# A change to a kernel

A Trainium2 kernel in Tile. Each change is traced through the code before it is run; then its result is given, and at the end why.

## The inputs

From the reference program:

~~~python
D_MODEL = 1024
BATCH = 1
SEQ = 256
DEPTH = 1
HEAD_DIM = 64
ATTN_HEADS = 8
ATTN_WIDTH = ATTN_HEADS * HEAD_DIM
MOBA_BLOCK = 256
MOBA_TOPK = 3
Q_CHUNK = 32
ROPE_THETA = 10000.0
RWKV_HEADS = 8
RWKV_WIDTH = RWKV_HEADS * HEAD_DIM
DECAY_LORA = 64
AAA_LORA = 64
GATE_LORA = 160
GN_EPS = 64e-5
N_EXPERTS = 32
TOP_K = 4
D_EXPERT = 1024
SWIGLU_ALPHA = 1.702
SWIGLU_LIMIT = 7.0
EXPERT_BLOCK = 128
LN_EPS = 1e-5
DEEPNORM_ALPHA = (2 * DEPTH) ** 0.25
DEEPNORM_BETA = (8 * DEPTH) ** -0.25
OFF_R = 0
OFF_K = OFF_R + RWKV_WIDTH
OFF_V = OFF_K + RWKV_WIDTH
OFF_WD = OFF_V + RWKV_WIDTH
OFF_AD = OFF_WD + DECAY_LORA
OFF_GD = OFF_AD + AAA_LORA
SHIFT_COLS = OFF_GD + GATE_LORA
OFF_Q = SHIFT_COLS
OFF_AK = OFF_Q + ATTN_WIDTH
OFF_AV = OFF_AK + ATTN_WIDTH
OFF_GATE_A = OFF_AV + ATTN_WIDTH
OFF_GATE_R = OFF_GATE_A + D_MODEL
IN_COLS = OFF_GATE_R + D_MODEL
kernel_name = 'hybrid_moba_rwkv7_moe_deepnorm'
_drawn_inputs = setup_inputs
def setup_inputs(seed: int = 0) -> dict:
    key = jax.random.key(seed)
    ks = iter(jax.random.split(key, 40))
    nrm = lambda shape, scale: jax.random.normal(next(ks), shape, jnp.float32) * scale
    L, D, E, F = DEPTH, D_MODEL, N_EXPERTS, D_EXPERT
    return {
        'x': nrm((BATCH, SEQ, D), 1.0),
        'w_in': nrm((L, D, IN_COLS), D ** -0.5),
        'mu_shift': jax.random.uniform(next(ks), (L, SHIFT_COLS), jnp.float32),
        'w0': nrm((L, RWKV_WIDTH), 0.5),
        'w_decay_up': nrm((L, DECAY_LORA, RWKV_WIDTH), DECAY_LORA ** -0.5),
        'a0': nrm((L, RWKV_WIDTH), 0.1),
        'w_aaa_up': nrm((L, AAA_LORA, RWKV_WIDTH), AAA_LORA ** -0.5),
        'w_gate_up': nrm((L, GATE_LORA, RWKV_WIDTH), GATE_LORA ** -0.5),
        'k_k': 0.85 + nrm((L, RWKV_WIDTH), 0.05),
        'k_a': 1.0 + nrm((L, RWKV_WIDTH), 0.05),
        'r_k': nrm((L, RWKV_HEADS, HEAD_DIM), 0.1),
        'lnx_g': 1.0 + nrm((L, RWKV_WIDTH), 0.02),
        'lnx_b': nrm((L, RWKV_WIDTH), 0.02),
        'w_attn_br': nrm((L, ATTN_WIDTH, D), ATTN_WIDTH ** -0.5),
        'w_rwkv_br': nrm((L, RWKV_WIDTH, D), RWKV_WIDTH ** -0.5),
        'w_out': nrm((L, D, D), D ** -0.5 * DEEPNORM_BETA),
        'ln1_g': 1.0 + nrm((L, D), 0.02),
        'ln1_b': nrm((L, D), 0.02),
        'w_router': nrm((L, D, E), D ** -0.5),
        'b_router': nrm((L, E), 0.01),
        'w1': nrm((L, E, D, 2 * F), D ** -0.5),
        'b1': nrm((L, E, 2 * F), 0.01),
        'w2': nrm((L, E, F, D), F ** -0.5 * DEEPNORM_BETA),
        'b2': nrm((L, E, D), 0.01),
        'ln2_g': 1.0 + nrm((L, D), 0.02),
        'ln2_b': nrm((L, D), 0.02),
    }
def setup_inputs(seed=0):
    import zlib
    import numpy as np
    out = dict(_drawn_inputs(seed))
    spreads = {}
    factors = {'a0': 3.574,
     'k_k': 7.028,
     'k_a': 3.564,
     'lnx_g': 5.051,
     'lnx_b': 8.0,
     'b_router': 3.182,
     'b1': 8.0,
     'b2': 8.0,
     'ln2_g': 2.851,
     'ln2_b': 2.807}
    for name, (base, spread) in spreads.items():
        noise = np.random.default_rng([zlib.crc32(name.encode()), seed]).standard_normal(out[name].shape)
        drawn = base * np.exp(spread * noise) if base else spread * noise
        out[name] = __import__('jax').numpy.asarray(drawn.astype(out[name].dtype))
    for name, factor in factors.items():
        out[name] = (out[name] * factor).astype(out[name].dtype)
    return out
~~~

## The kernel

This version passes the check below. Parts that the changes do not touch are left out, as marked.

~~~python
import math
from contextlib import ExitStack
import numpy as np
import concourse.bass as bass
import concourse.tile as tile
from concourse import mybir
from concourse._compat import with_exitstack
FT = mybir.dt.float32
FR = mybir.dt.float32r
I32 = mybir.dt.int32
AF = mybir.ActivationFunctionType
OP = mybir.AluOpType
AX = mybir.AxisListType
T = 256
D = 1024
NH = 8
E = 32
F = 1024
CAP = 64
ALPHA = 2.0 ** 0.25
LN_EPS = 1e-5
GN_EPS = 64e-5
KAPPA = math.exp(-0.5)
BIG = 1e30
PRIORITY = {'s13': 142, 'gup': -149, 'sm0': -27, 's2': 52, 'bon': 135, 'gn1': -513, 'at': 395, 'qk2': 143, 's3': 251,
# ... lines 26 to 29 left out
ON_POOL = {6: (0,), 4: (0, 1), 2: (), 21: (0, 1), 14: (0, 1), 8: (0,), 15: (), 1: ()}
P_MU, P_OM, P_W0, P_A0, P_KK, P_KA, P_RK, P_LG, P_LB, P_OKA, P_G1, P_B1, P_AG1 = 0, 15, 30, 34, 38, 42, 46, 50, 54, 58, 62, 70, 78
A_ID, A_TRI, A_IOTA, A_ONE, A_N = 0, 128, 256, 320, 321
B_AM, B_BO, B_CM, B_COS, B_SIN, B_HS, B_HT, B_N = 0, 256, 384, 640, 768, 896, 928, 1440
# ... lines 34 to 58 left out
def hybrid_kernel(ctx, tc, xt_d, x_d, win_d, w0_d, ups_d, up2_d, par_d, cA_d, cB_d, wbr_d, wout_d,
                  rows_d, wr_d, br_d, w1_d, b1_d, w2_d, w2l_d, b2_d, out_d, dbg=None):
    nc = tc.nc
    slots = ctx.enter_context(tc.tile_pool(name="slots", bufs=1))
    misc = ctx.enter_context(tc.tile_pool(name="misc", bufs=1))
    work = ctx.enter_context(tc.tile_pool(name="work", bufs=2))
    psum = ctx.enter_context(tc.tile_pool(name="psum", bufs=1, space=bass.MemoryType.PSUM))
    dram = ctx.enter_context(tc.tile_pool(name="dram", bufs=1, space=bass.MemoryType.DRAM))
    V, A, PE, G = nc.vector, nc.scalar, nc.tensor, nc.gpsimd
    cnt = [0]
    def slot(i, shape, dt=FT):
        cnt[0] += 1
        return slots.tile([128] + shape, dt, name=f"s{i}_{cnt[0]}", tag=f"s{i}")
    def bank(i, shape=(512,)):
        cnt[0] += 1
        return psum.tile([128] + list(shape), FT, name=f"b{i}_{cnt[0]}", tag=f"b{i}")
    def dump(name, ap):
        if dbg is not None:
            dbg(name, ap)
    cur = ["", None]
    def sec(name):
        old = cur[0]
        if cur[1] is not None:
            cur[1].__exit__(None, None, None)
        off = PRIORITY.get(name, 0)
        cur[:] = name, tc.high_priority(offset=off) if off else None
        if off:
            cur[1].__enter__()
        return old
# ... lines 88 to 90 left out
    RAW, HL = {}, {}
    def load(n):
        if n >= len(chunks):
            return
        kind, i = chunks[n]
        RAW[n] = slot(raw_of.get(n, raws[n % 2]), [2048])
        src = (win_d if kind == "in" else wbr_d)[i]
        for c in (slice(0, 1024), slice(1024, 2048)) if n == 1 else (slice(0, 2048),):
            nc.sync.dma_start(RAW[n][:, c], src.rearrange("p a b -> p (a b)")[:, c])
    def split(n):
        if n >= len(chunks):
            return
        hi, lo = slot(hls[2 * n % 4], [2048], FR), slot(hls[2 * n % 4 + 1], [2048], FR)
# ... lines 104 to 111 left out
        load(n + 2)
    def mm3(ps, lhs, rhs, first, last):
        PE.matmul(ps, lhs[0], rhs[0], start=first, stop=False)
        PE.matmul(ps, lhs[0], rhs[1], start=False, stop=False)
        PE.matmul(ps, lhs[1], rhs[0], start=False, stop=last)
# ... lines 117 to 121 left out
    par = misc.tile([128, 94], FT, name="par")
# ... lines 123 to 137 left out
    cA = misc.tile([128, A_N], FT, name="cA")
# ... lines 139 to 145 left out
    wr = misc.tile([128, 8, E], FT, name="wr")
    nc.sync.dma_start(wr, wr_d)
    brow = misc.tile([1, E], FT, name="brow")
    nc.sync.dma_start(brow, br_d)
    ident = cA[:, A_ID:A_ID + 128]
    bones = cB[:, B_BO:B_BO + 128]
# ... lines 152 to 156 left out
    def pc(c):
        return par[:, c:c + 1]
    V.tensor_scalar(par[:, P_OM:P_OM + 15], par[:, P_MU:P_MU + 15], -1.0, 1.0, op0=OP.mult, op1=OP.add)
    V.tensor_scalar(par[:, P_OKA:P_OKA + 4], par[:, P_KA:P_KA + 4], -1.0, 1.0, op0=OP.mult, op1=OP.add)
    eps = misc.tile([128, 2], FT, name="eps")
# ... lines 162 to 165 left out
    G.memset(smask.rearrange("p (c i) -> p c i", i=64)[:, :, 0:1], 0.0)
    def proj_fm(ps, n, c0):
        for kt in range(8):
            mm3(ps, [w[:, kt, c0:c0 + 128] for w in HL[n]], (xh[:, kt], xl[:, kt]), kt == 0, kt == 7)
    def shift(dst, ps, mc, m=128):
        A.activation(dst, ps, AF.Copy, scale=par[:m, P_OM + mc:P_OM + mc + 1])
        V.scalar_tensor_tensor(dst[:, 1:T], ps[:, 0:T - 1], par[:m, P_MU + mc:P_MU + mc + 1], dst[:, 1:T],
                               op0=OP.mult, op1=OP.add)
# ... lines 174 to 177 left out
    for kt in range(8):
        for tt in range(2):
# ... lines 180 to 185 left out
        for tt in range(2):
# ... lines 187 to 204 left out
    KS = slot(13, [4, 4, 2, 64])
    sqk = KS.rearrange("p f c x i -> p (f c x i)")[:, 0:1024].rearrange("p (f t) -> p f t", f=4)
    fl = "p f t -> p (f t)"
    def proj_chunk(n, b, dst, f0, mc):
        split(n + 1)
        ps = bank(b, (2, T))
        for h in range(2):
            proj_fm(ps[:, h], n, 128 * h)
            shift(dst[:, f0 + h], ps[:, h], mc + h)
# ... lines 214 to 240 left out
    A.activation(einc.rearrange(fl), sg.rearrange(fl), AF.Exp, scale=-KAPPA)
    A.activation(eneg.rearrange(fl), sg.rearrange(fl), AF.Exp, scale=KAPPA)
# ... lines 243 to 252 left out
        ps = bank(3 + f2, (2, T))
# ... lines 254 to 260 left out
    V.tensor_tensor(k, k, sqk, op=OP.mult)
# ... lines 262 to 271 left out
    KR = slot(8, [4, 4, 2, 64])
# ... lines 273 to 277 left out
    eC = misc.tile([128, 4, 4], FT, name="eC")
    A.copy(eC, einc.rearrange(ch, i=64)[:, :, :, 63])
# ... lines 280 to 283 left out
    for kt in range(8):
        PE.matmul(pd, pc(P_B1 + kt).to_broadcast([128, 128]), wr[:, kt], start=kt == 0, stop=False)
    PE.matmul(pd, cA[0:1, A_ONE:A_ONE + 1].to_broadcast([1, 128]), brow, start=False, stop=True)
    lgb = misc.tile([128, E], FT, name="lgb")
    V.tensor_copy(lgb, pd)
    V.tensor_tensor(wr, wr, par[:, P_G1:P_G1 + 8, None].to_broadcast([128, 8, E]), op=OP.mult)
    for kt in range(8):
        PE.matmul(pm, ones, wr[:, kt], start=kt == 0, stop=kt == 7)
    mean = misc.tile([128, E], FT, name="mean")
# ... lines 293 to 309 left out
    AT = [slot(11, [2, 8, 2, 64]), slot(12, [2, 8, 2, 64])]
    nblk = dram.tile([4, 32, 2, 8, 32], FT, name="nblk")
    for c in range(4):
        tt, pr = divmod(c, 2)
# ... lines 314 to 327 left out
    NB, TB = blk[:64, 0], blk[:64, 1]
# ... lines 329 to 334 left out
    VU = slot(16, [4, 512])
    for tt in range(2):
        ps = bank(4 + tt)
# ... lines 338 to 341 left out
    KN = slot(9, [4, 512])
    for c in range(4):
        ps = bank(2 + c)
# ... lines 345 to 351 left out
        tt, pr = divmod(c, 2)
        hk, hn = slice(64 * pr, 64 * pr + 64), slice(64 - 64 * pr, 128 - 64 * pr)
        ps = bank(2 + c)
# ... lines 355 to 366 left out
    UB = NB
    V.tensor_copy(UB, TB.rearrange("q i k -> q k i"))
    tblk = dram.tile([2, 4, 16, 32, 32], FT, name="tblk")
    nc.scalar.dma_start(tblk[0].rearrange("g q i k -> (g q) i k"), TB)
    nc.scalar.dma_start(tblk[1].rearrange("g q i k -> (g q) i k"), UB)
    TU = slot(13, [2, 2, 8, 64])
# ... lines 373 to 384 left out
        lo, hi = slice(64 - 64 * pr, 96 - 64 * pr), slice(96 - 64 * pr, 128 - 64 * pr)
        for tt in range(2):
# ... lines 387 to 391 left out
        lo, hi = slice(64 - 64 * pr, 96 - 64 * pr), slice(96 - 64 * pr, 128 - 64 * pr)
        for tt in range(2):
# ... lines 394 to 402 left out
    gst = misc.tile([128, 2, 4, 8], FT, name="gst")
# ... lines 404 to 412 left out
    for c in range(4):
        sec("c%d" % c)
        tt, pr = divmod(c, 2)
        hk, hn = slice(64 * pr, 64 * pr + 64), slice(64 - 64 * pr, 128 - 64 * pr)
        H = Hs[c % 2]
        py = bank(3, (4, 128))
# ... lines 419 to 460 left out
        V.tensor_reduce(out=st[:, 0], in_=Yt, op=OP.add, axis=AX.X)
# ... lines 462 to 464 left out
        V.tensor_reduce(out=st[:, 1], in_=qt, op=OP.add, axis=AX.X)
# ... lines 466 to 468 left out
        ps = bank(4 + tt, (4, 128))
# ... lines 470 to 482 left out
    PT = s23[:, 0:1536].rearrange("p (f q) -> p f q", f=4)
# ... lines 484 to 487 left out
    def proj_tok(n, b):
        split(n + 1)
        ps = bank(b, (2, 256))
        for tt in range(2):
            tk = slice(128 * tt, 128 * tt + 128)
            for kt in range(8):
                mm3(ps[:, tt], (xh[:, kt, tk], xl[:, kt, tk]), [w[:, kt] for w in HL[n]], kt == 0, kt == 7)
        return ps
    for u in range(4):
        sec("qk%d" % u)
        which, half = divmod(u, 2)
        ps = proj_tok(7 + u, u % 2)
        for tt in range(2):
# ... lines 501 to 510 left out
        ps = proj_tok(11 + half, half)
# ... lines 512 to 515 left out
        ps = bank(6 + f % 2, (2, T))
# ... lines 517 to 521 left out
    def gate_chunk(j):
        dst = gA if j < 4 else gR
        split(14 + j)
        ps = bank(j % 2, (2, T))
        for h in range(2):
            proj_fm(ps[:, h], 13 + j, 128 * h)
        A.activation(dst[:, 2 * (j % 4):2 * (j % 4) + 2], ps, AF.Sigmoid)
    yAs = slot(13, [2, 4, T], FR)
    st = misc.tile([128, 4, 16], FT, name="smst", tag="smst")
    cm = cB[:, B_CM:B_CM + 256]
    for h in range(2):
        hp = slice(64 * h, 64 * h + 64)
        sec("sm%d" % h)
        P = slot(22, [4, 384])
# ... lines 536 to 546 left out
        V.tensor_reduce(out=mx[:, 0:4], in_=P[:, :, 0:128], op=OP.max, axis=AX.X)
        V.tensor_reduce(out=mx[:, 4:8], in_=P[:, :, 128:384], op=OP.max, axis=AX.X)
# ... lines 549 to 569 left out
        for f2 in range(2):
            pv = bank(6 + f2, (2, T))
            for ff in range(2):
                f = 2 * f2 + ff
                hv = slice(128 * f + 64 * h, 128 * f + 64 * h + 64)
                PE.matmul(pv[hp, ff], va_tok[:, 0, hv], PT[:, f, 0:256], start=True, stop=False)
                PE.matmul(pv[hp, ff, 128:256], va_tok[:, 1, hv], PT[:, f, 256:384], start=False, stop=True)
            A.copy(yAs[hp, 0, 2 * f2:2 * f2 + 2], pv[hp])
            V.tensor_tensor(yAs[hp, 1, 2 * f2:2 * f2 + 2], pv[hp], yAs[hp, 0, 2 * f2:2 * f2 + 2].bitcast(FT),
                            op=OP.subtract)
    free, late = [24, 19], ["acts", "Y2"]
    MW, MSLOT, LATE = {}, {}, {}
    ORD = [(e, i) for e in range(E - 2) for i in range(12)]
    ORD += [(e, i) for s in (range(8), range(8, 12)) for e in (E - 2, E - 1) for i in s]
    def mload():
        n = len(MW)
        if n >= 12 * E:
            return
        e, i = n_ = ORD[n]
        MSLOT[n_] = free.pop(0)
        last = n >= 12 * E - 4
        w = MW[n_] = slot(MSLOT[n_], [4, 512] if last else [2, 1024])
        src = w1_d[e, i] if i < 8 else w2l_d[i - 8] if last else w2_d[e, i - 8]
        src = src.rearrange("p (k n) -> p k n", n=512 if last else 1024)
        if last:
            for k in (slice(0, 2), slice(2, 3), slice(3, 4)) if n == 12 * E - 1 else (slice(0, 2), slice(2, 4)):
                nc.sync.dma_start(w[:, k], src[:, k])
        else:
            nc.sync.dma_start(w, src)
    def mfill(*more):
        free.extend(more)
        while free and len(MW) < 12 * E:
            mload()
    def mdone(n):
        if late:
            LATE[late.pop(0)] = MSLOT[n]
        else:
            free.append(MSLOT[n])
            mload()
    sec("")
    def wout_raw(n):
        RAW[n] = slot(raw_of[n], [2, 1024])
        nc.sync.dma_start(RAW[n], wout_d[256 * (n - 25):256 * (n - 24)].rearrange("(k p) n -> p k n", p=128))
    for n in (25, 26):
        wout_raw(n)
    mfill(1, 0, 22, 23, 21, 6, 7, 14, 17)
    for br, (ys_, gt) in enumerate(((yAs, gA), (yRs, gR))):
        for cc in range(2):
            n = 21 + 2 * br + cc
            sec("br%d" % (2 * br + cc))
            split(n + 1)
            if n == 22:
                mx = [slot(i, [2, 4, T], FR) for i in (13, 10)]
                xtok = slot(8, [2, D])
                nc.scalar.dma_start(xtok, x_d)
            for dd in range(2):
# ... lines 626 to 643 left out
    PIECES = (((0, 512), (512, 512)), ((0, 512), (512, 256), (768, 256)))
    def pout(tt, c0, m):
        return po[2 * tt + c0 // 512 if c0 % 512 == 0 else 4][:, 0:m]
    wos, NK = {}, 5
    def wout_mm(kt, tt, c0, m=512):
        tk, ns = slice(128 * tt, 128 * tt + 128), slice(c0, c0 + m)
        mm3(pout(tt, c0, m), [mx[kt // 4][:, x, kt % 4, tk] for x in range(2)], (wos[kt][:, 0, ns], wos[kt][:, 1, ns]), kt == 0, kt == 7)
    for kt in range(8):
# ... lines 652 to 655 left out
        if kt in (1, 3):
# ... lines 657 to 666 left out
    lst = misc.tile([128, 2, 28], FT, name="lst", tag="smst")
    rt = misc.tile([128, 7, 2, 36], FT, name="rt")
    lg, mr, sel, gate, posm = rt[:, 0], rt[:, 1], rt[:, 2, :, 0:E], rt[:, 3, :, 0:E], rt[:, 4, :, 0:E]
    m8, gs = rt[:, 5, :, 0:8], rt[:, 6, :, 0:3]
    G.memset(lg[:, :, E:36], -3e38)
    for tt in range(2):
# ... lines 673 to 675 left out
        for i, (c0, m) in enumerate(PIECES[tt]):
# ... lines 677 to 682 left out
            zT = misc.tile([128, 4, 128], FT, name="zT", tag="b1s")
# ... lines 684 to 692 left out
        V.bn_aggr(out=st[:, 24:26], in_=st[:, 0:24])
# ... lines 694 to 696 left out
        V.max(out=m8[:, tt], in_=lg[:, tt, 0:E])
        V.tensor_copy(gs[:, tt, 0:1], m8[:, tt, 0:1])
        V.memset(m8[:, tt, 4:8], -3e38)
        V.match_replace(out=mr[:, tt], in_to_replace=m8[:, tt], in_values=lg[:, tt], imm_value=3e38)
        V.tensor_scalar(sel[:, tt], mr[:, tt, 0:E], 1e38, None, op0=OP.is_ge)
        V.scalar_tensor_tensor(st[:, 27:28], st[:, 24:25], -1.0, st[:, 26:27], op0=OP.mult, op1=OP.mult)
        A.activation(z, z, AF.Identity, scale=st[:, 26:27], bias=st[:, 27:28])
        if tt:
            PE.matmul(pp, ones, sel[:, 0], start=True, stop=False)
        PE.matmul(pp, tri, sel[:, tt], start=tt == 0, stop=True)
        V.scalar_tensor_tensor(posm[:, tt], pp, 1.0, sel[:, tt], op0=OP.add, op1=OP.mult)
    b1s = misc.tile([128, 512], FT, name="b1s", tag="b1s")
    nc.scalar.dma_start(b1s, b1_d.rearrange("e (q n) -> (e q) n", n=512))
    sec("")
    mfill(*[s for s in hls if s not in free and s not in MSLOT.values()])
    dump("lg", lg[:, :, 0:E])
    ext = slot(10, [2048])
    XG, oh = ext[:, 0:1024].rearrange("p (d s) -> p d s", d=8), ext[:, 1024:1280].rearrange("p (t s) -> p t s", t=2)
    OT = {}
    iota = cA[:, None, A_IOTA:A_IOTA + 64]
    def gather(p, banks=(4, 7)):
        for tt in range(2):
            V.tensor_tensor(oh[:, tt].rearrange("p (e s) -> p e s", e=2), iota.to_broadcast([128, 2, 64]),
                            posm[:, tt, 2 * p:2 * p + 2, None].to_broadcast([128, 2, 64]), op=OP.is_equal)
        pg = [bank(i, (4, 128)) for i in banks]
        for tt in range(2):
            for d in range(8):
                PE.matmul(pg[d // 4][:, d % 4], xtok[:, tt, 128 * d:128 * d + 128], oh[:, tt],
                          start=tt == 0 and d % 4 == 0, stop=tt == 1 and d % 4 == 3)
        for d in range(8):
            src, dst = pg[d // 4][:, d % 4], XG[:, d]
            if d % 2:
                A.activation(dst, src, AF.Identity, scale=pc(P_G1 + d), bias=pc(P_B1 + d))
            else:
                V.tensor_scalar(dst, src, pc(P_G1 + d), pc(P_B1 + d), op0=OP.mult, op1=OP.add)
    gather(0, (2, 6))
    ps = bank(5, (4, E))
    for tt in range(2):
        PE.matmul(ps[0:1, 0], ones[:, 0:1], sel[:, tt], start=tt == 0, stop=tt == 1)
    cnt_f = misc.tile([1, 2], FT, name="cnt_f")
    cnt_i = misc.tile([1, 1], I32, name="cnt_i")
    V.tensor_reduce(out=cnt_f[:, 0:1], in_=ps[0:1, 0], op=OP.max, axis=AX.X)
    V.tensor_copy(cnt_i, cnt_f[:, 0:1])
    V.tensor_scalar(gs[:, :, 0:1], gs[:, :, 0:1], -1.0, None, op0=OP.mult)
    for tt in range(2):
        A.activation(gate[:, tt], lg[:, tt, 0:E], AF.Exp, bias=gs[:, tt, 0:1])
        V.scalar_tensor_tensor(gate[:, tt], gate[:, tt], 1.0, sel[:, tt], op0=OP.mult, op1=OP.mult,
                               accum_out=gs[:, tt, 1:2])
        V.reciprocal(gs[:, tt, 2:3], gs[:, tt, 1:2])
        V.tensor_scalar(gate[:, tt], gate[:, tt], gs[:, tt, 2:3], None, op0=OP.mult)
    dump("G", gate)
    V.tensor_scalar(par[:, P_AG1:P_AG1 + 16], par[:, P_G1:P_G1 + 16], ALPHA, None, op0=OP.mult)
    def slot_gates(p):
        ps = bank(7)
        for j in range(2):
            for tt in range(2):
                for x in range(2):
                    PE.matmul(ps[64 * x:64 * x + 64, j:j + 1], oh[:, tt, 64 * j:64 * j + 64],
                              gate[:, tt, 2 * p + j:2 * p + j + 1], start=tt == 0, stop=tt == 1)
        sg_ = work.tile([128, 2], FT, name="sgate", tag="sgate")
        V.tensor_copy(sg_, ps[:, 0:2])
        ps = bank(7, (2, 128))
        for tt in range(2):
            PE.transpose(ps[:, tt], oh[:, tt], ident)
        ot = ext[:, 1280 + 256 * (p % 2):1536 + 256 * (p % 2)]
        A.copy(ot, ps.rearrange("p t n -> p (t n)"))
        OT[p] = (sg_, ot)
    acc = [bank(i) for i in range(4)]
    def residual(tt, n):
        ps = bank(7, (4, 128))
        for i in range(4):
            c0 = 512 * n + 128 * i
            PE.transpose(ps[:, i], xtok[:, tt, c0:c0 + 128], ident)
        for i in range(4):
            d = 4 * n + i
            if i % 2:
                A.activation(hT[:, i], ps[:, i], AF.Identity, scale=pc(P_AG1 + d), bias=pc(P_AG1 + 8 + d))
            else:
                V.tensor_scalar(hT[:, i], ps[:, i], pc(P_AG1 + d), pc(P_AG1 + 8 + d), op0=OP.mult, op1=OP.add)
        for i in range(4):
            PE.matmul(acc[2 * tt + n][:, 128 * i:128 * i + 128], hT[:, i], ident, start=i == 0, stop=False)
    def scatter(p):
        ot = OT[p][1]
        for n in range(2):
            for tt in range(2):
                PE.matmul(acc[2 * tt + n], ot[:, 128 * tt:128 * tt + 128], Y2[:, n], start=False, stop=False)
    def second(e):
        ps = bank(6)
        for ft in range(8):
            b, g_, hf = ft // 4, (ft // 2) % 2, ft % 2
            w = MW[e, 8 + ft // 2]
            for n in range(2):
                PE.matmul(ps[64 * n:64 * n + 64], aTs[e % 2][:, b, hf, 64 * g_:64 * g_ + 64],
                          w[:, hf, 512 * n:512 * n + 512], start=ft == 0, stop=ft == 7)
            if ft % 2:
                mdone((e, 8 + ft // 2))
        if e < E - 2:
            ep = slice(64 * (e % 2), 64 * (e % 2) + 64)
            A.copy(Y2[ep, 0], ps[0:64])
            V.tensor_copy(Y2[ep, 1], ps[64:128])
        else:
            for n in range(2):
                last_rows(0, 512 * n, ps[64 * n:64 * n + 64])
    def last_rows(j, c0, ps):
        hi, lo = (YL[64 * j:64 * j + 64, x, c0:c0 + ps.shape[-1]] for x in range(2))
        A.copy(hi, ps)
        V.tensor_tensor(lo, ps, hi.bitcast(FT), op=OP.subtract)
    for e in range(E):
        p, j = divmod(e, 2)
        for b in range(2):
            ps = bank(4 + b)
            for kt in range(8):
                w = MW[e, 4 * b + kt // 2]
                for g_ in range(2):
                    PE.matmul(ps[64 * g_:64 * g_ + 64], XG[:, kt, 64 * j:64 * j + 64],
                              w[:, kt % 2, 512 * g_:512 * g_ + 512], start=kt == 0, stop=False)
                if kt % 2:
                    mdone((e, 4 * b + kt // 2))
            for g_ in range(2):
                r = 4 * e + 2 * b + g_
                PE.matmul(ps[64 * g_:64 * g_ + 64], ident[:, r:r + 1].to_broadcast([128, 64]), b1s, start=False, stop=True)
            if b == 0 and j == 0:
                slot_gates(p)
            if e == 0 and b == 0:
                s2 = slot(LATE["acts"], [8, 256])
                gl, sw, acts = s2[:, 0], s2[:, 1], (s2[:, 2], s2[:, 3])
                aTs = [s2[:, i:i + 2].rearrange("p b (h s) -> p b h s", h=2) for i in (4, 6)]
                hT = s2[:, 6:8].rearrange("p a (b t) -> p (a b) t", b=2)
            pv = ps.rearrange("p (f two) -> p f two", two=2)
            ln = acts[b]
            V.tensor_scalar(gl, pv[:, :, 0], 7.0, None, op0=OP.min)
            A.activation(sw, gl, AF.Sigmoid, scale=1.702)
            V.tensor_scalar(ln, pv[:, :, 1], 7.0, -7.0, op0=OP.min, op1=OP.max)
            V.scalar_tensor_tensor(ln, ln, 1.0, gl, op0=OP.add, op1=OP.mult)
            V.scalar_tensor_tensor(ln, ln, OT[p][0][:, j:j + 1], sw, op0=OP.mult, op1=OP.mult)
            if e == E - 1 and b:
                A.activation(lst[:, 0, 15:16], sw[:, 0:1], AF.Sqrt)
        if e == 0:
            y2 = slot(LATE["Y2"], [4, 512])
            Y2, b2s, rows = y2[:, 0:2], y2[0:32, 2:4], y2[32:48, 2, 0:128]
            nc.scalar.dma_start(b2s, b2_d.rearrange("e (a n) -> e a n", a=2))
            nc.scalar.dma_start(rows, rows_d)
        if e == 1:
            for tt in range(2):
                for n in range(2):
                    residual(tt, n)
        if e % 2 == 0 and e:
            scatter(e // 2 - 1)
        if e == min(8, E - 3):
            gT = s2[0:32, 6]
            ps = bank(7)
            for tt in range(2):
                PE.transpose(ps[0:32, 128 * tt:128 * tt + 128], gate[:, tt], ident)
            A.copy(gT, ps[0:32, 0:T])
            for tt in range(2):
                for n in range(2):
                    PE.matmul(acc[2 * tt + n], gT[:, 128 * tt:128 * tt + 128], b2s[:, n],
                              start=False, stop=False)
        if e == E - 5:
            late.append("ln2")
        if e == E - 4:
            ln2 = slot(LATE["ln2"], [2, D])
            for i in range(4):
                ps = bank(7, (4, 128))
                for m in range(4):
                    PE.matmul(ps[:, m], ident[32:48, 32 + 4 * i + m:33 + 4 * i + m].to_broadcast([16, 128]), rows,
                              start=True, stop=True)
                A.copy(ln2[:, i // 2, 512 * (i % 2):512 * (i % 2) + 512], ps.rearrange("p m n -> p (m n)"))
        if e == E - 1:
            YL, otl = slot(free.pop(0), [2, D], FR), slot(free.pop(0), [256], FR)
            V.tensor_copy(otl, OT[p][1])
        if j == 1 and p + 1 < E // 2:
            gather(p + 1)
        ps = bank(6, (2, 2, 128))
        for b in range(2):
            for hf in range(2):
                PE.transpose(ps[:, b, hf], acts[b][:, 128 * hf:128 * hf + 128], ident)
        A.copy(aTs[e % 2], ps)
        if e < E - 2:
            second(e)
    most = nc.values_load(cnt_i[0:1, 0:1], min_val=0, max_val=T)
    w = [slot(i, [2, 1024]) for i in free[:4]]
    b1t, o4, xg, sw4 = slot(free[4], [2, 2, 512]), slot(free[5], [4, 512]), slot(10, [8, 64]), slot(free[6], [8, 256])
    sml = slot(free[7], [2048])
    ohf, ysb = sml[:, 0:256].rearrange("p (t x s) -> p t x s", t=2, x=2), sml[:, 256:768]
    aT = sml[:, 768:1280].rearrange("p (b h s) -> p b h s", b=2, h=2)
    pb = {i: bank(i) for i in (4, 5, 6, 7)}
    def more(e, rot):
        def wload(j):
            for i in range(4):
                src = w1_d[bass.ds(e, 1), 4 * j + i] if j < 2 else w2_d[bass.ds(e, 1), i]
                nc.sync.dma_start(w[i], src.rearrange("o p (k n) -> p (o k) n", n=1024))
# ... lines 889 to 892 left out
        oh = ohf
        og = o4[:, 1, 0:256].rearrange("p (t x s) -> p t x s", t=2, x=2)
        oT = o4[:, 2, 0:256]
        for tt in range(2):
# ... lines 897 to 899 left out
        ps = pb[7].rearrange("p (d s) -> p d s", d=8)
# ... lines 901 to 905 left out
        ps = pb[7]
        for tt in range(2):
# ... lines 908 to 929 left out
        ps = pb[6]
        wload(2)
        for ft in range(8):
# ... lines 933 to 937 left out
        for tt in range(2):
# ... lines 939 to 943 left out
        V.tensor_copy(rot[:, :, :, 0:E - 1], nx[:, :, :, 1:E])
        V.tensor_scalar(rot[:, 0, :, E - 1], nx[:, 0, :, 0], -float(CAP), None, op0=OP.add)
        V.tensor_copy(rot[:, 1, :, E - 1], nx[:, 1, :, 0])
    with tc.If(most > CAP):
        rot = rt[:, 0:2, :, 0:E]
        V.tensor_scalar(rot[:, 0], posm, -float(CAP), None, op0=OP.add)
        V.tensor_copy(rot[:, 1], gate)
        for b in range(1, T // CAP):
            with tc.If(most > CAP * b):
                with tc.For_i(0, E, 1) as e:
                    more(e, rot)
    second(E - 2)
    for n in range(2):
        ps = [bank(4 + 2 * n + a) for a in range(2)]
        for ft in range(8):
            b, g_, hf = ft // 4, (ft // 2) % 2, ft % 2
            for a in range(2):
                PE.matmul(ps[a][64 * a:64 * a + 64, 0:256], aTs[1][:, b, hf, 64 * g_:64 * g_ + 64],
                          MW[E - 1, 8 + 2 * n + ft // 4][:, ft % 4, 256 * a:256 * a + 256], start=ft == 0, stop=ft == 7)
        for a in range(2):
            last_rows(1, 512 * n + 256 * a, ps[a][64 * a:64 * a + 64, 0:256])
        for x in range(2):
            for tt in range(2):
                PE.matmul(acc[2 * tt + n], otl[:, 128 * tt:128 * tt + 128], YL[:, x, 512 * n:512 * n + 512],
                          start=False, stop=x == 1)
        for tt in range(2):
            V.bn_stats(out=lst[:, tt, 6 * n:6 * n + 6], in_=acc[2 * tt + n])
    zs = slot(free[0], [2, D])
    ov = out_d[0].rearrange("(t p) n -> p t n", p=128)
    for tt in range(2):
        st = lst[:, tt]
        V.bn_aggr(out=st[:, 12:14], in_=st[:, 0:12])
        if tt:
            V.tensor_scalar(st[:, 15:16], st[:, 12:13], -1.0, None, op0=OP.mult)
        A.activation(st[:, 14:15], st[:, 13:14], AF.Sqrt, bias=eps[:, 1:2])
        V.reciprocal(st[:, 14:15], st[:, 14:15])
    A.activation(st[:, 15:16], st[:, 15:16], AF.Copy, scale=st[:, 14:15])
    for tt in range(2):
# ... lines 982 to 992 left out
_ORDER = [(512, 1024), (0, 512), (1024, 1536), (1824, 5408)]
def layouts(i):
    c = np.ascontiguousarray
    x, w_in = i["x"][0], i["w_in"][0]
    cols = np.concatenate([np.arange(a, b) for a, b in _ORDER])
    per = lambda v: v.reshape(-1, 128).T
    mu = i["mu_shift"][0]
    par = np.zeros((128, 59), np.float32)
    par[:, 0:14] = per(mu[:1792])
    par[:32, 14] = mu[1792:1824]
    for n, name in enumerate(("w0", "a0", "k_k", "k_a", "r_k", "lnx_g", "lnx_b")):
        par[:, 15 + 4 * n:19 + 4 * n] = per(i[name][0].reshape(-1))
    par[:, 43:51] = per(i["ln1_g"][0])
    par[:, 51:59] = per(i["ln1_b"][0])
    cA, cB = shape_constants()
    wbr = np.stack([i["w_attn_br"][0], i["w_rwkv_br"][0]]).reshape(2, 4, 128, 2, 512)
    return {
        "xt": c(x.T.reshape(8, 128, T).transpose(1, 0, 2)),
        "x": c(x.reshape(2, 128, D).transpose(1, 0, 2)),
        "win": c(w_in[:, cols].reshape(8, 128, 20, 256).transpose(2, 1, 0, 3)),
        "w0": c(w_in[:, 1536:1824].reshape(8, 128, 288).transpose(1, 0, 2)),
        "ups": c(np.stack([np.concatenate([i["w_decay_up"][0], i["w_aaa_up"][0]], 0), i["w_gate_up"][0][:128]], 1)),
        "up2": c(i["w_gate_up"][0][128:]),
        "par": par, "cA": cA, "cB": cB,
        "wbr": c(wbr.transpose(0, 3, 2, 1, 4).reshape(4, 128, 4, 512)),
        "wout": c(i["w_out"][0]),
        "rows": c(np.concatenate([i["ln2_g"][0], i["ln2_b"][0]]).reshape(16, 128)),
        "wr": c(i["w_router"][0].reshape(8, 128, E).transpose(1, 0, 2)),
        "br": c(i["b_router"]),
        "w1": c(i["w1"][0].reshape(E, 4, 2, 128, 2, 1024).transpose(0, 4, 1, 3, 2, 5).reshape(E, 8, 128, 2048)),
        "b1": i["b1"][0],
        "w2": c(i["w2"][0].reshape(E, 4, 2, 128, 1024).transpose(0, 1, 3, 2, 4).reshape(E, 4, 128, 2048)),
        "w2l": c(i["w2"][0, E - 1].reshape(2, 4, 128, 2, 512).transpose(3, 0, 2, 1, 4).reshape(4, 128, 2048)),
        "b2": i["b2"][0],
    }
def kernel(**inputs):
    import concourse.bacc as bacc
    from concourse.bass_utils import run_bass_kernel_spmd
    nc = bacc.Bacc("TRN2", target_bir_lowering=False, num_devices=1)
    arrays, args = {}, []
    for name, a in layouts({n: np.asarray(v) for n, v in inputs.items()}).items():
        arrays[f"in_{name}_dram"] = a
        args.append(nc.dram_tensor(f"in_{name}_dram", a.shape, mybir.dt.from_np(a.dtype), kind="ExternalInput").ap())
    args.append(nc.dram_tensor("out_0_dram", (1, T, D), FT, kind="ExternalOutput").ap())
    with tile.TileContext(nc) as tc:
        hybrid_kernel(tc, *args)
    r = run_bass_kernel_spmd(nc, [arrays], core_ids=[0])
    return r.results[0]["out_0_dram"]
~~~

## The check

Each version is built for the chip and then run in the instruction-level simulator with its race detector on. The run must end, and the outputs must be finite and agree with the reference within bounds. A version can fail by a data race, a semaphore race, a deadlock, NaN or inf, wrong values, a read of memory that it has not written, or a refusal by the build. The simulator fills memory that was never written with NaN and refuses most reads of bytes that still belong to an earlier tile. Tile gives a tile its slot at its first write; tiles of one tag take their slots in the order in which the code first writes them, while other ready work may be reordered; a deadlock over slots is found when the kernel is built.

## Change 1, to the kernel above

~~~diff
--- before.py
+++ after.py
@@ -577,10 +577,15 @@
             A.copy(yAs[hp, 0, 2 * f2:2 * f2 + 2], pv[hp])
             V.tensor_tensor(yAs[hp, 1, 2 * f2:2 * f2 + 2], pv[hp], yAs[hp, 0, 2 * f2:2 * f2 + 2].bitcast(FT),
                             op=OP.subtract)
-    free, late = [24, 19], ["acts", "Y2"]
+    free, late = [24, 19, 25], ["acts", "Y2"]
     MW, MSLOT, LATE = {}, {}, {}
-    ORD = [(e, i) for e in range(E - 2) for i in range(12)]
-    ORD += [(e, i) for s in (range(8), range(8, 12)) for e in (E - 2, E - 1) for i in s]
+    ORD = []
+    for e in range(E):
+        parts = [range(4), range(4, 8)]
+        first = [[(e, i) for i in r] for r in parts]
+        second_ = [(e - 1, i) for i in range(8, 12)] if e else []
+        ORD += first[0] + (first[1] + second_ if e % 2 else second_ + first[1])
+    ORD += [(E - 1, i) for i in range(8, 12)]
     def mload():
         n = len(MW)
         if n >= 12 * E:
@@ -710,19 +715,26 @@
     sec("")
     mfill(*[s for s in hls if s not in free and s not in MSLOT.values()])
     dump("lg", lg[:, :, 0:E])
+    order = tc.manual_schedule(engines={mybir.EngineType.PE})
+    order.__enter__()
     ext = slot(10, [2048])
     XG, oh = ext[:, 0:1024].rearrange("p (d s) -> p d s", d=8), ext[:, 1024:1280].rearrange("p (t s) -> p t s", t=2)
-    OT = {}
+    rows = ext[32:48, 1280:1408]
+    OT = misc.tile([128, 2, 256], FR, name="OT")
+    idr = misc.tile([128, 128], FR, name="idr")
+    b1r = misc.tile([128, 2, 512], FR, name="b1r")
+    SG = {}
     iota = cA[:, None, A_IOTA:A_IOTA + 64]
-    def gather(p, banks=(4, 7)):
+    def gather(p, banks=(7, 4)):
         for tt in range(2):
             V.tensor_tensor(oh[:, tt].rearrange("p (e s) -> p e s", e=2), iota.to_broadcast([128, 2, 64]),
                             posm[:, tt, 2 * p:2 * p + 2, None].to_broadcast([128, 2, 64]), op=OP.is_equal)
         pg = [bank(i, (4, 128)) for i in banks]
-        for tt in range(2):
-            for d in range(8):
-                PE.matmul(pg[d // 4][:, d % 4], xtok[:, tt, 128 * d:128 * d + 128], oh[:, tt],
-                          start=tt == 0 and d % 4 == 0, stop=tt == 1 and d % 4 == 3)
+        for h in range(2):
+            for tt in range(2):
+                for d in range(4 * h, 4 * h + 4):
+                    PE.matmul(pg[h][:, d % 4], xtok[:, tt, 128 * d:128 * d + 128], oh[:, tt],
+                              start=tt == 0 and d % 4 == 0, stop=tt == 1 and d % 4 == 3)
         for d in range(8):
             src, dst = pg[d // 4][:, d % 4], XG[:, d]
             if d % 2:
@@ -737,6 +749,9 @@
     cnt_i = misc.tile([1, 1], I32, name="cnt_i")
     V.tensor_reduce(out=cnt_f[:, 0:1], in_=ps[0:1, 0], op=OP.max, axis=AX.X)
     V.tensor_copy(cnt_i, cnt_f[:, 0:1])
+    A.copy(idr, ident)
+    A.copy(b1r[:, 0], b1s)
+    V.tensor_tensor(b1r[:, 1], b1s, b1r[:, 0].bitcast(FT), op=OP.subtract)
     V.tensor_scalar(gs[:, :, 0:1], gs[:, :, 0:1], -1.0, None, op0=OP.mult)
     for tt in range(2):
         A.activation(gate[:, tt], lg[:, tt, 0:E], AF.Exp, bias=gs[:, tt, 0:1])
@@ -753,17 +768,11 @@
                 for x in range(2):
                     PE.matmul(ps[64 * x:64 * x + 64, j:j + 1], oh[:, tt, 64 * j:64 * j + 64],
                               gate[:, tt, 2 * p + j:2 * p + j + 1], start=tt == 0, stop=tt == 1)
-        sg_ = work.tile([128, 2], FT, name="sgate", tag="sgate")
-        V.tensor_copy(sg_, ps[:, 0:2])
-        ps = bank(7, (2, 128))
-        for tt in range(2):
-            PE.transpose(ps[:, tt], oh[:, tt], ident)
-        ot = ext[:, 1280 + 256 * (p % 2):1536 + 256 * (p % 2)]
-        A.copy(ot, ps.rearrange("p t n -> p (t n)"))
-        OT[p] = (sg_, ot)
+        SG[p] = work.tile([128, 2], FT, name="sgate", tag="sgate")
+        V.tensor_copy(SG[p], ps[:, 0:2])
     acc = [bank(i) for i in range(4)]
     def residual(tt, n):
-        ps = bank(7, (4, 128))
+        ps = bank(6, (4, 128))
         for i in range(4):
             c0 = 512 * n + 128 * i
             PE.transpose(ps[:, i], xtok[:, tt, c0:c0 + 128], ident)
@@ -775,105 +784,123 @@
                 V.tensor_scalar(hT[:, i], ps[:, i], pc(P_AG1 + d), pc(P_AG1 + 8 + d), op0=OP.mult, op1=OP.add)
         for i in range(4):
             PE.matmul(acc[2 * tt + n][:, 128 * i:128 * i + 128], hT[:, i], ident, start=i == 0, stop=False)
-    def scatter(p):
-        ot = OT[p][1]
-        for n in range(2):
+    def output_biases():
+        gT = s2[0:32, 6]
+        ps = bank(6)
+        for tt in range(2):
+            PE.transpose(ps[0:32, 128 * tt:128 * tt + 128], gate[:, tt], ident)
+        A.copy(gT, ps[0:32, 0:T])
+        for tt in range(2):
+            for n in range(2):
+                PE.matmul(acc[2 * tt + n], gT[:, 128 * tt:128 * tt + 128], b2s[:, n], start=False, stop=False)
+    def scatter(p, ns=(0, 1)):
+        for n in ns:
             for tt in range(2):
-                PE.matmul(acc[2 * tt + n], ot[:, 128 * tt:128 * tt + 128], Y2[:, n], start=False, stop=False)
-    def second(e):
+                for x in range(2):
+                    PE.matmul(acc[2 * tt + n], OT[:, p % 2, 128 * tt:128 * tt + 128], Y2[:, x, 512 * n:512 * n + 512],
+                              start=False, stop=False)
+    def rows_out(e, c0, ps):
+        ep = slice(64 * (e % 2), 64 * (e % 2) + 64)
+        hi, lo = (Y2[ep, x, c0:c0 + ps.shape[-1]] for x in range(2))
+        A.copy(hi, ps)
+        V.tensor_tensor(lo, ps, hi.bitcast(FT), op=OP.subtract)
+    def second(e, between=None):
         ps = bank(6)
         for ft in range(8):
             b, g_, hf = ft // 4, (ft // 2) % 2, ft % 2
             w = MW[e, 8 + ft // 2]
+            if ft == 4 and between:
+                between()
             for n in range(2):
                 PE.matmul(ps[64 * n:64 * n + 64], aTs[e % 2][:, b, hf, 64 * g_:64 * g_ + 64],
                           w[:, hf, 512 * n:512 * n + 512], start=ft == 0, stop=ft == 7)
             if ft % 2:
                 mdone((e, 8 + ft // 2))
-        if e < E - 2:
-            ep = slice(64 * (e % 2), 64 * (e % 2) + 64)
-            A.copy(Y2[ep, 0], ps[0:64])
-            V.tensor_copy(Y2[ep, 1], ps[64:128])
-        else:
-            for n in range(2):
-                last_rows(0, 512 * n, ps[64 * n:64 * n + 64])
-    def last_rows(j, c0, ps):
-        hi, lo = (YL[64 * j:64 * j + 64, x, c0:c0 + ps.shape[-1]] for x in range(2))
-        A.copy(hi, ps)
-        V.tensor_tensor(lo, ps, hi.bitcast(FT), op=OP.subtract)
+        for n in range(2):
+            rows_out(e, 512 * n, ps[64 * n:64 * n + 64])
+    def first(e, b):
+        j = e % 2
+        ps = bank(4 + b)
+        r = 4 * e + 2 * b
+        for x in range(2):
+            PE.matmul(ps, idr[:, r:r + 2, None].to_broadcast([128, 2, 64]), b1r[:, x], start=x == 0, stop=False)
+        for kt in range(8):
+            w = MW[e, 4 * b + kt // 2]
+            for g_ in range(2):
+                PE.matmul(ps[64 * g_:64 * g_ + 64], XG[:, kt, 64 * j:64 * j + 64],
+                          w[:, kt % 2, 512 * g_:512 * g_ + 512], start=False, stop=kt == 7)
+            if kt % 2:
+                mdone((e, 4 * b + kt // 2))
+        return ps
+    def act(e, b, ps):
+        pv = ps.rearrange("p (f two) -> p f two", two=2)
+        ln = acts[b]
+        V.tensor_scalar(gl, pv[:, :, 0], 7.0, None, op0=OP.min)
+        A.activation(sw, gl, AF.Sigmoid, scale=1.702)
+        V.tensor_scalar(ln, pv[:, :, 1], 7.0, -7.0, op0=OP.min, op1=OP.max)
+        V.scalar_tensor_tensor(ln, ln, 1.0, gl, op0=OP.add, op1=OP.mult)
+        V.scalar_tensor_tensor(ln, ln, SG[e // 2][:, e % 2:e % 2 + 1], sw, op0=OP.mult, op1=OP.mult)
+    def turn(e, bs, p=None):
+        ps = bank(7, (4, 128))
+        for i, b in enumerate(bs):
+            for hf in range(2):
+                PE.transpose(ps[:, 2 * i + hf], acts[b][:, 128 * hf:128 * hf + 128], ident)
+        if p is not None:
+            for tt in range(2):
+                PE.transpose(ps[:, 2 + tt], oh[:, tt], ident)
+        for i, b in enumerate(bs):
+            A.copy(aTs[e % 2][:, b], ps[:, 2 * i:2 * i + 2])
+        if p is not None:
+            A.copy(OT[:, p % 2], ps[:, 2:4].rearrange("p t n -> p (t n)"))
+    def second_norm_rows(i):
+        ps = bank(7, (4, 128))
+        for m in range(4):
+            PE.matmul(ps[:, m], ident[32:48, 32 + 4 * i + m:33 + 4 * i + m].to_broadcast([16, 128]), rows,
+                      start=True, stop=True)
+        A.copy(ln2[:, i // 2, 512 * (i % 2):512 * (i % 2) + 512], ps.rearrange("p m n -> p (m n)"))
     for e in range(E):
         p, j = divmod(e, 2)
-        for b in range(2):
-            ps = bank(4 + b)
-            for kt in range(8):
-                w = MW[e, 4 * b + kt // 2]
-                for g_ in range(2):
-                    PE.matmul(ps[64 * g_:64 * g_ + 64], XG[:, kt, 64 * j:64 * j + 64],
-                              w[:, kt % 2, 512 * g_:512 * g_ + 512], start=kt == 0, stop=False)
-                if kt % 2:
-                    mdone((e, 4 * b + kt // 2))
-            for g_ in range(2):
-                r = 4 * e + 2 * b + g_
-                PE.matmul(ps[64 * g_:64 * g_ + 64], ident[:, r:r + 1].to_broadcast([128, 64]), b1s, start=False, stop=True)
-            if b == 0 and j == 0:
-                slot_gates(p)
-            if e == 0 and b == 0:
-                s2 = slot(LATE["acts"], [8, 256])
-                gl, sw, acts = s2[:, 0], s2[:, 1], (s2[:, 2], s2[:, 3])
-                aTs = [s2[:, i:i + 2].rearrange("p b (h s) -> p b h s", h=2) for i in (4, 6)]
-                hT = s2[:, 6:8].rearrange("p a (b t) -> p (a b) t", b=2)
-            pv = ps.rearrange("p (f two) -> p f two", two=2)
-            ln = acts[b]
-            V.tensor_scalar(gl, pv[:, :, 0], 7.0, None, op0=OP.min)
-            A.activation(sw, gl, AF.Sigmoid, scale=1.702)
-            V.tensor_scalar(ln, pv[:, :, 1], 7.0, -7.0, op0=OP.min, op1=OP.max)
-            V.scalar_tensor_tensor(ln, ln, 1.0, gl, op0=OP.add, op1=OP.mult)
-            V.scalar_tensor_tensor(ln, ln, OT[p][0][:, j:j + 1], sw, op0=OP.mult, op1=OP.mult)
-            if e == E - 1 and b:
-                A.activation(lst[:, 0, 15:16], sw[:, 0:1], AF.Sqrt)
+        ps = first(e, 0)
         if e == 0:
-            y2 = slot(LATE["Y2"], [4, 512])
-            Y2, b2s, rows = y2[:, 0:2], y2[0:32, 2:4], y2[32:48, 2, 0:128]
+            s2 = slot(LATE["acts"], [8, 256])
+            gl, sw, acts = s2[:, 0], s2[:, 1], (s2[:, 2], s2[:, 3])
+            aTs = [s2[:, i:i + 2].rearrange("p b (h s) -> p b h s", h=2) for i in (4, 6)]
+            hT = s2[:, 6:8].rearrange("p a (b t) -> p (a b) t", b=2)
+            b2s = slot(LATE["Y2"], [2, 512])[0:32]
             nc.scalar.dma_start(b2s, b2_d.rearrange("e (a n) -> e a n", a=2))
             nc.scalar.dma_start(rows, rows_d)
-        if e == 1:
-            for tt in range(2):
-                for n in range(2):
-                    residual(tt, n)
-        if e % 2 == 0 and e:
-            scatter(e // 2 - 1)
-        if e == min(8, E - 3):
-            gT = s2[0:32, 6]
-            ps = bank(7)
-            for tt in range(2):
-                PE.transpose(ps[0:32, 128 * tt:128 * tt + 128], gate[:, tt], ident)
-            A.copy(gT, ps[0:32, 0:T])
-            for tt in range(2):
-                for n in range(2):
-                    PE.matmul(acc[2 * tt + n], gT[:, 128 * tt:128 * tt + 128], b2s[:, n],
-                              start=False, stop=False)
+        if j == 0:
+            turn(e - 1, (1,) if e else (), p)
+            if e:
+                second(e - 1)
+            else:
+                for i in range(4):
+                    residual(i // 2, i % 2)
+            slot_gates(p)
+            act(e, 0, ps)
+            act(e, 1, first(e, 1))
+            turn(e, (0,))
+            if e:
+                scatter(p - 1)
+        else:
+            act(e, 0, ps)
+            turn(e - 1, (1,))
+            act(e, 1, first(e, 1))
+            if e == 1:
+                output_biases()
+                Y2 = slot(LATE["Y2"], [2, 1024], FR)
+            if e < E - 1:
+                gather(p + 1)
+                second(e - 1)
+            turn(e, (0,))
+        if e == E - 6:
+            late.append("ln2")
         if e == E - 5:
-            late.append("ln2")
-        if e == E - 4:
             ln2 = slot(LATE["ln2"], [2, D])
-            for i in range(4):
-                ps = bank(7, (4, 128))
-                for m in range(4):
-                    PE.matmul(ps[:, m], ident[32:48, 32 + 4 * i + m:33 + 4 * i + m].to_broadcast([16, 128]), rows,
-                              start=True, stop=True)
-                A.copy(ln2[:, i // 2, 512 * (i % 2):512 * (i % 2) + 512], ps.rearrange("p m n -> p (m n)"))
-        if e == E - 1:
-            YL, otl = slot(free.pop(0), [2, D], FR), slot(free.pop(0), [256], FR)
-            V.tensor_copy(otl, OT[p][1])
-        if j == 1 and p + 1 < E // 2:
-            gather(p + 1)
-        ps = bank(6, (2, 2, 128))
-        for b in range(2):
-            for hf in range(2):
-                PE.transpose(ps[:, b, hf], acts[b][:, 128 * hf:128 * hf + 128], ident)
-        A.copy(aTs[e % 2], ps)
-        if e < E - 2:
-            second(e)
+        if E - 5 <= e < E - 1:
+            second_norm_rows(e - E + 5)
+    A.activation(lst[:, 0, 15:16], sw[:, 0:1], AF.Sqrt)
+    order.__exit__(None, None, None)
     most = nc.values_load(cnt_i[0:1, 0:1], min_val=0, max_val=T)
     w = [slot(i, [2, 1024]) for i in free[:4]]
     b1t, o4, xg, sw4 = slot(free[4], [2, 2, 512]), slot(free[5], [4, 512]), slot(10, [8, 64]), slot(free[6], [8, 256])
@@ -952,22 +979,20 @@
             with tc.If(most > CAP * b):
                 with tc.For_i(0, E, 1) as e:
                     more(e, rot)
-    second(E - 2)
-    for n in range(2):
-        ps = [bank(4 + 2 * n + a) for a in range(2)]
-        for ft in range(8):
-            b, g_, hf = ft // 4, (ft // 2) % 2, ft % 2
+    with tc.manual_schedule(engines={mybir.EngineType.PE}):
+        second(E - 2, lambda: turn(E - 1, (1,)))
+        for n in range(2):
+            ps = [bank(4 + 2 * n + a) for a in range(2)]
+            for ft in range(8):
+                b, g_, hf = ft // 4, (ft // 2) % 2, ft % 2
+                for a in range(2):
+                    PE.matmul(ps[a][64 * a:64 * a + 64, 0:256], aTs[1][:, b, hf, 64 * g_:64 * g_ + 64],
+                              MW[E - 1, 8 + 2 * n + ft // 4][:, ft % 4, 256 * a:256 * a + 256], start=ft == 0, stop=ft == 7)
             for a in range(2):
-                PE.matmul(ps[a][64 * a:64 * a + 64, 0:256], aTs[1][:, b, hf, 64 * g_:64 * g_ + 64],
-                          MW[E - 1, 8 + 2 * n + ft // 4][:, ft % 4, 256 * a:256 * a + 256], start=ft == 0, stop=ft == 7)
-        for a in range(2):
-            last_rows(1, 512 * n + 256 * a, ps[a][64 * a:64 * a + 64, 0:256])
-        for x in range(2):
+                rows_out(E - 1, 512 * n + 256 * a, ps[a][64 * a:64 * a + 64, 0:256])
+            scatter(E // 2 - 1, (n,))
             for tt in range(2):
-                PE.matmul(acc[2 * tt + n], otl[:, 128 * tt:128 * tt + 128], YL[:, x, 512 * n:512 * n + 512],
-                          start=False, stop=x == 1)
-        for tt in range(2):
-            V.bn_stats(out=lst[:, tt, 6 * n:6 * n + 6], in_=acc[2 * tt + n])
+                V.bn_stats(out=lst[:, tt, 6 * n:6 * n + 6], in_=acc[2 * tt + n])
     zs = slot(free[0], [2, D])
     ov = out_d[0].rearrange("(t p) n -> p t n", p=128)
     for tt in range(2):
@@ -1028,7 +1053,7 @@
 def kernel(**inputs):
     import concourse.bacc as bacc
     from concourse.bass_utils import run_bass_kernel_spmd
-    nc = bacc.Bacc("TRN2", target_bir_lowering=False, num_devices=1)
+    nc = bacc.Bacc("TRN2", target_bir_lowering=False, num_devices=1, dynamic_dma_scratch_size=1024)
     arrays, args = {}, []
     for name, a in layouts({n: np.asarray(v) for n, v in inputs.items()}).items():
         arrays[f"in_{name}_dram"] = a
~~~

### Trace

1. The diff, in order.
- `free` gains tag s25. `ORD` is rebuilt to interleave the second-layer loads of expert e-1 with the first-layer loads of e.
- PE gets a manual order from `ext` to the end of the loop. `rows` moves to `ext[32:48, 1280:1408]`. New misc tiles are `OT` [2,256], `idr` [128] and `b1r` [2,512], all FR.
- `gather` uses banks 7 and 4, half by half.
- `slot_gates` loses its transposes. `residual` moves to bank 6. `output_biases` becomes a function.
- `scatter` takes FR hi/lo operands, and `rows_out` writes `Y2` as [2,1024].
- `first`, `act`, `turn` and `second_norm_rows` replace the loop body.
- The tail uses `Y2` and `OT` in place of `YL` and `otl`, and the scratch argument is 1024.

2. Is the load order the order of use? Expert 0 gives (0,0..3),(0,4..7). Expert 1 gives (1,0..3),(1,4..7),(0,8..11). Expert 2 gives (2,0..3),(1,8..11),(2,4..7). Execution at e=1 is `first(1,0)`, `first(1,1)`, `second(0)`. At e=2 it is `first(2,0)`, `second(1)`, `first(2,1)`. At e=31 it is `first(31,0)`, `first(31,1)`, then `second(30)` after the If, then (31,8..11). The two orders agree everywhere. The total is 32*8 + 31*4 + 4 = 384 = 12*E. The last four are (31,8..11), matching `last = n >= 12 * E - 4` and `w2l_d[i - 8]`. First-in, first-out use of slots makes no cycle.

3. Are there enough free slots at `free[7]`? Eight tiles are still held there, (30,8..11) and (31,8..11), as in the old order. The old code also popped two for `YL` and `otl`; those pops are gone and one tag is added, so `free` is three entries longer than before. The index is in range.

4. Late slots: `first(0,0)` calls `mdone` four times. The first two give `LATE["acts"]`=24 and `LATE["Y2"]`=19, before either is read. "ln2" is appended at the end of e=26, and the first `mdone` in e=27 fills it. `ln2 = slot(LATE["ln2"], ...)` at the end of e=27 comes later, with `(27,0)` fully read.

5. Space. The additions are 2*256*4=2048, 128*4=512, 2*512*4=4096, and 8192 if s25 is a new tag: 14848 bytes. The Trainium skill's SBUF page puts the descriptor scratch at 16 KiB per partition. Cutting it to 1024 returns 15360, so the net is 512 bytes less. The sum fits s25 being new; `hls` and `raw_of` are left out, so that is not shown directly. The printed DMAs are issued from `nc.sync` and `nc.scalar`, which do not use the software ring.

6. Bias matmul. `idr[:, r:r + 2, None].to_broadcast([128, 2, 64])` has 128 columns, column m selecting row r+m//64. With r=4e+2b this is the old `4 * e + 2 * b + g_`. The last slice at e=31, b=1 is 126:128, inside the tile. Both operands are FR; `A.copy(idr, ident)` and the two `b1r` writes precede the loop. The x=0 matmul starts all 128 partitions and 512 columns, and the later half-height matmuls have `start=False`. Can those lose the bias? The PSUM page says bits are set per quadrant and column by any matmul write, so every later write adds. That closes it.

7. Banks at even e: `first(e,0)` takes bank 4, `turn` 7, `second` 6, `slot_gates` 7, then `act(e,0,ps)` reads bank 4. No bank-4 tile is created in between. `first(e,1)` takes 5, and `turn` 7. Odd e: bank 4 is read by `act(e,0,ps)` before `gather(p + 1)` reuses 7 and 4. `first(e,1)` is in bank 5. At e=0 four `residual` calls use bank 6 after gather(0) has emptied it, and acc[2] reuses bank 2 after gather(0). PE is pinned to code order, and each later tile of a tag follows the older tile's last reader in that code, so no slot cycle appears.

8. `oh` and `XG`. gather(1) at e=1 rewrites `oh` after `turn(-1,(),0)` and `slot_gates(0)` at e=0, and rewrites `XG` after `first(1,1)`. At e=2 `turn(1,(1,),1)` and `slot_gates(1)` read the new `oh`. The last gather is gather(15) at e=29; e=31 is excluded by `e < E - 1`. In the swapped gather loops each bank has one start, at tt=0 and d%4==0.

9. `acts` and `aTs`. At e=1, `act(1,0)` rewrites acts[0] after `turn(0,(0,))` at e=0; `turn(0,(1,))` reads acts[1] before `act(1,1)` rewrites it. `second(0)` reads aTs[0] with both halves written. At e=2 `turn(1,(1,),1)` completes aTs[1] for `second(1)`. At e=31 the half for b=1 stays in acts[1] until `second(E - 2, lambda: turn(E - 1, (1,)))`. `second(30)` reads aTs[0], while that turn writes aTs[1]. The final loop reads aTs[1] after it. Lines of `more` are left out; its printed views are `w`, `b1t`, `o4`, `xg`, `sw4`, `sml`, on separate tiles. `turn(-1,(),0)` writes and reads only columns 2 and 3 of bank 7.

10. Does `hT` or `gT` collide with aTs[1]? Both lie in s2 rows 6 and 7. The residuals finish their reads in code at e=0, `output_biases` at e=1, and `turn(1,(0,))` follows them. Tile adds the waits for these overlaps.

11. `Y2`: b2s occupies the s19 tile and is read by `output_biases` at e=1. `Y2 = slot(LATE["Y2"], [2, 1024], FR)` follows. `second(0)` fills rows 0:64, `second(1)` at e=2 fills 64:128, and `scatter(0)` then reads all 128. Middle, e=16: `second(15)` completes pair 7, `scatter(7)` uses OT[:,1], and `turn` for p=8 wrote OT[:,0]. Last: `rows_out(30)` and `rows_out(31)` write both halves after `scatter(14)` at e=30, and `scatter(15, (n,))` reads the columns just written for n. OT[:,1] for p=15 dates from e=30. No NaN byte is read.

12. Legality of `V.tensor_tensor(lo, ps, hi.bitcast(FT))`: one input is PSUM and one is SBUF, so the rule on two SBUF inputs in different quadrants does not apply. The output is SBUF. `A.copy` crosses from a PSUM half to an SBUF half, starting at 0 or 64. `scatter` multiplies FR by FR. `rows` and `ident[32:48, ...]` both start at partition 32, and columns 1280:1408 are outside `XG` and `oh`.

13. Does dropping the last `stop` on `acc` matter? `scatter` always gives `stop=False`, and then `V.bn_stats` reads. The PSUM page says last_mm has no observable effect and a synchronised partial read is allowed. Tile waits for the matmuls before that read. Values are complete; whether the simulator keeps a stricter rule is not stated.

14. Values: `residual` starts each acc bank once at i=0, and biases and scatters add to it. Gates are still applied once, by `SG[e // 2][:, e % 2:...]`. SG has two buffers and SG[p] is last read at e=2p+1, before SG[p+1]. OT holds only 0 and 1, exact in FR. Y2 as hi plus lo keeps nearly full fp32. `sw` feeding the early Sqrt is a sigmoid, hence nonnegative.

15. Weighing: no printed line leads to a fault. The riskiest new access is the delayed read of acts[1] of expert 31 across the If, closed by s2 staying allocated and by `turn(E - 1, (1,))` standing before the final loop. Remaining doubts are the missing stop, the manual-order call and the tight space, any of which would show as a build or simulator refusal. The forecast is a pass.

Verdict before the run: it passes the check (chance of passing: 79 in 100).

### Result

The version was refused by the build.

~~~text
AssertionError: matmul: the stationary operand (lhsT) lowers to [[128, 128], [1, 2], [0, 64]], which must be a [K, M] pattern with exactly one free dimension (got 3 dims including the partition dim); slice or rearrange lhsT so its free dims merge (the compiler back end: "RHS AP can only have one free dimension")
  line 1063, in kernel: hybrid_kernel(tc, *args)
  line 863, in hybrid_kernel: ps = first(e, 0)
  line 826, in first: PE.matmul(ps, idr[:, r:r + 2, None].to_broadcast([128, 2, 64]), b1r[:, x], start=x == 0, stop=False)
~~~

## Why change 1 failed

Another version passed the same check. Against the failing version (the hunks that bear on the fault; 2 others are left out):

~~~diff
--- before.py
+++ after.py
@@ -615,6 +615,10 @@
     def wout_raw(n):
         RAW[n] = slot(raw_of[n], [2, 1024])
         nc.sync.dma_start(RAW[n], wout_d[256 * (n - 25):256 * (n - 24)].rearrange("(k p) n -> p k n", p=128))
+    bo = misc.tile([128, 128], FT, name="bo")
+    A.copy(bo, bones)
+    dup = misc.tile([128, 64], FT, name="dup")
+    V.tensor_tensor(dup, ident[:, 0:64], ident[:, 64:128], op=OP.add)
     for n in (25, 26):
         wout_raw(n)
     mfill(1, 0, 22, 23, 21, 6, 7, 14, 17)
@@ -711,7 +715,8 @@
         PE.matmul(pp, tri, sel[:, tt], start=tt == 0, stop=True)
         V.scalar_tensor_tensor(posm[:, tt], pp, 1.0, sel[:, tt], op0=OP.add, op1=OP.mult)
     b1s = misc.tile([128, 512], FT, name="b1s", tag="b1s")
-    nc.scalar.dma_start(b1s, b1_d.rearrange("e (q n) -> (e q) n", n=512))
+    for g_ in range(2):
+        nc.scalar.dma_start(b1s[64 * g_:64 * g_ + 64], b1_d.rearrange("e (b g n) -> g (e b) n", b=2, g=2)[g_])
     sec("")
     mfill(*[s for s in hls if s not in free and s not in MSLOT.values()])
     dump("lg", lg[:, :, 0:E])
@@ -721,7 +726,6 @@
     XG, oh = ext[:, 0:1024].rearrange("p (d s) -> p d s", d=8), ext[:, 1024:1280].rearrange("p (t s) -> p t s", t=2)
     rows = ext[32:48, 1280:1408]
     OT = misc.tile([128, 2, 256], FR, name="OT")
-    idr = misc.tile([128, 128], FR, name="idr")
     b1r = misc.tile([128, 2, 512], FR, name="b1r")
     SG = {}
     iota = cA[:, None, A_IOTA:A_IOTA + 64]
@@ -749,7 +753,6 @@
     cnt_i = misc.tile([1, 1], I32, name="cnt_i")
     V.tensor_reduce(out=cnt_f[:, 0:1], in_=ps[0:1, 0], op=OP.max, axis=AX.X)
     V.tensor_copy(cnt_i, cnt_f[:, 0:1])
-    A.copy(idr, ident)
     A.copy(b1r[:, 0], b1s)
     V.tensor_tensor(b1r[:, 1], b1s, b1r[:, 0].bitcast(FT), op=OP.subtract)
     V.tensor_scalar(gs[:, :, 0:1], gs[:, :, 0:1], -1.0, None, op0=OP.mult)
@@ -821,9 +824,10 @@
     def first(e, b):
         j = e % 2
         ps = bank(4 + b)
-        r = 4 * e + 2 * b
+        pick = misc.tile([128, 128], FR, name="pick", tag="pick")
+        A.activation(pick, bo, AF.Copy, scale=dup[:, 2 * e + b:2 * e + b + 1])
         for x in range(2):
-            PE.matmul(ps, idr[:, r:r + 2, None].to_broadcast([128, 2, 64]), b1r[:, x], start=x == 0, stop=False)
+            PE.matmul(ps, pick, b1r[:, x], start=x == 0, stop=False)
         for kt in range(8):
             w = MW[e, 4 * b + kt // 2]
             for g_ in range(2):
~~~

The Python build stops at the first bias matmul in `first(0, 0)`. `idr[:, r:r + 2, None].to_broadcast([128, 2, 64])` has two columns of step 1, each repeated 64 times with step 0. The message gives the lowering as `[[128, 128], [1, 2], [0, 64]]`: the partition dimension plus two free dimensions. Steps 1 and 0 cannot merge into a single stride, so the 128 columns of lhsT are not one `[K, M]` free dimension.

The rule comes from the message: the stationary operand needs exactly one free dimension. The passing kernel met it with `ident[:, r:r + 1].to_broadcast([128, 64])`, one column of step 0, issued once per `g_`.

The repair builds a contiguous `pick` [128, 128] and passes that whole tile as lhsT, which cures the fault. The new `b1s` DMA puts the row for (e, b, g) at partition 64*g + 2*e + b. Column c = 2*e + b of `dup` is one at partitions c and 64 + c. Multiplied by `bo`, it selects row c for outputs 0 to 63 and row 64 + c for outputs 64 to 127. This needs `bones` to be the 64-block mask, which is likely, but its values are not printed. `idr` then has no use and goes.

On a chip. The build refuses this version, so no program exists and nothing reaches a chip.

The trace in hindsight. Step 6 went wrong. It worked out that "column m selecting row r+m//64" and checked the values, the dtype and the slice end 126:128, then closed on the has_written bits. It took for granted that a pattern which enumerates 128 columns is a valid stationary operand. Writing it as step and count pairs, [1, 2] then [0, 64], shows two free dimensions that do not merge. The replaced line, with a lone step-0 dimension, marks the contrast. Step 12, on legality, looked at `rows_out`, `scatter` and `rows` and passed over this new lhsT.

Step 5 reads the scratch argument as bytes per partition and returns 15360; the printed text does not state that unit, so its net of 512 bytes saved is an assumption. Step 13 is right that the failing version gives no last `stop` on `acc`. The printed hunks do not show whether the passing version adds one, and whether its absence would have failed alone was not run. Step 15 named a refusal as a remaining doubt, for other reasons.

To carry over. When a change merges matmuls through a broadcast lhsT, write that operand as step and count pairs and check that its free dimensions collapse to one, besides checking which rows it selects.
